# A change to a kernel

A Trainium2 kernel in raw Bass. Each change is traced through the code before it is run; then its result is given, and at the end why.

## The inputs

From the reference program:

~~~python
D_MODEL = 1024
BATCH = 1
SEQ = 256
DEPTH = 1
N_HEADS = 16
HEAD_DIM = 64
ATTN_WIDTH = N_HEADS * HEAD_DIM
MOBA_BLOCK = 256
MOBA_TOPK = 3
MOBA_QBLOCK = 32
SSD_EXPAND = 2
SSD_INNER = SSD_EXPAND * D_MODEL
SSD_HEAD_DIM = 64
SSD_HEADS = SSD_INNER // SSD_HEAD_DIM
SSD_GROUPS = 8
SSD_STATE = 128
SSD_CONV = 4
SSD_CHUNK = 256
SSD_GN = SSD_GROUPS * SSD_STATE
SSD_CONV_CH = SSD_INNER + 2 * SSD_GN
PEER_HEADS = 8
PEER_NKEYS = 128
PEER_EXPERTS = PEER_NKEYS * PEER_NKEYS
PEER_QDIM = 256
PEER_TOPK = 16
PEER_TBLOCK = 128
N_BRANCH = 2
EPS = 1e-6
IN_COLS = 3 * ATTN_WIDTH + SSD_INNER + SSD_CONV_CH + SSD_HEADS + N_BRANCH * D_MODEL
DEPTH_2 = 2
GRID_W = 64
CTX_LEN = 256
NA_HEADS = 8
NA_HEAD_DIM = 64
NA_WIDTH = NA_HEADS * NA_HEAD_DIM
NA_KH = 8
NA_KW = 16
HG_HEADS = 4
HG_KEY_DIM = 128
HG_VAL_DIM = 128
HG_KEY = HG_HEADS * HG_KEY_DIM
HG_VAL = HG_HEADS * HG_VAL_DIM
HG_CHUNK = 32
D_FF = 2816
CONV_W = 3
N_EVEN = (DEPTH_2 + 1) // 2
N_ODD = DEPTH_2 // 2
def setup_inputs(seed=0):
    out = dict(first_inputs(seed))
    for name, value in second_inputs(seed + 1).items():
        if name != "x":
            out[name + "_2"] = value
    return out
def setup_inputs(seed=0):
    import zlib
    import numpy as np
    out = dict(_drawn_inputs(seed))
    spreads = {}
    factors = {'norm1_g': 2.905,
     'q_norm_g': 8.0,
     'k_norm_g': 8.0,
     'conv_b': 3.471,
     'ssd_norm_g': 4.97,
     'norm2_g': 8.0,
     'ctx_2': 2.689,
     'norm_mix_w_2': 5.177,
     'norm_ffn_w_2': 6.795,
     'na_rpb_2': 8.0,
     'hg_lb_logits_2': 8.0,
     'hg_norm_w_2': 8.0,
     'od_conv_b_2': 64.0,
     'ffn_conv_b_2': 8.0,
     'final_norm_w_2': 8.149,
     'd_skip': 3.729}
    for name, (base, spread) in spreads.items():
        noise = np.random.default_rng([zlib.crc32(name.encode()), seed]).standard_normal(out[name].shape)
        drawn = base * np.exp(spread * noise) if base else spread * noise
        out[name] = __import__('jax').numpy.asarray(drawn.astype(out[name].dtype))
    for name, factor in factors.items():
        out[name] = (out[name] * factor).astype(out[name].dtype)
    return out
~~~

## The kernel

This version passes the check below. Parts that the changes do not touch are left out, as marked.

~~~python
import numpy as np
import concourse.bass as bass
from concourse import mybir
from contextlib import ExitStack
NRAW = 7
NSPLIT = 4
AHEAD = 3
NMOD = 4
LATER = 2
PC = {}
def _columns():
    at = 0
# ... lines 13 to 29 left out
    def wait_ge(self, sem, n):
        if n > self.passed.get(id(sem), 0):
            self.passed[id(sem)] = n
            self.e.wait_ge(sem, n)
class Chain:
    def __init__(self, sem):
        self.sem, self.n = sem, 0
    def up(self):
        self.n += 1
        return self.sem
class Banks:
# ... lines 41 to 57 left out
    def full(self, key, units):
        b, _ = self.use[key]
# ... lines 60 to 70 left out
class Stream:
    def __init__(self, m, S):
        self.m, self.S = m, S
        self.units, self.at, self.rank, self.split, self.low = [], {}, {}, [], []
        self.kinds, self.nlow = "V", {"V": 0, "G": 0}
        self.done, self.free, self.nused, self.marks, self.mods = {}, {}, 0, {}, []
    def add(self, key, w, at, c0, width, whole=False):
# ... lines 78 to 80 left out
        if not whole:
            kind = self.kinds[len(self.split) % len(self.kinds)]
# ... lines 83 to 109 left out
def build(nc, D, out):
# ... lines 111 to 116 left out
    X = mybir.AxisListType.X
    es = ExitStack()
    with es:
# ... lines 120 to 136 left out
        with ExitStack() as part:
            with ExitStack() as plain_:
                arp = sb(plain_, "arenap", [128, 128 * 256])
            har = [sb(part, f"arenar{i}", [128, 32, 256], f32r) for i in range(4)]
            scp, hh = sb(part, "scp", [128, 8 * 256]), sb(part, "hh", [128, 4, 256], f32r)
        with ExitStack() as part:
            J2, sc2, x2t = sb(part, "J2", [128, 4, 128]), sb(part, "sc2", [128, 9 * 256]), sb(part, "x2", [128, 8, 256])
            with ExitStack() as layer:
                xch, xcl = sb(layer, "xch", [128, 8, 256], f32r), sb(layer, "xcl", [128, 8, 256], f32r)
                ar2 = sb(layer, "arena2", [128, 107 * 256])
            with ExitStack() as layer:
                xfh, xfl = sb(layer, "xfh", [128, 22, 256], f32r), sb(layer, "xfl", [128, 22, 256], f32r)
                ar3 = sb(layer, "arena3", [128, 64 * 256])
        spill = nc.dram_tensor("x_scratch", (128, 2048), f32, kind="Internal").ap().rearrange("p (a b) -> p a b", b=256)
        ps = [es.enter_context(nc.psum_tensor(f"ps{i}", [128, 512], f32)) for i in range(8)]
        S = Sems(nc, es)
        B = Banks(ps, S)
        W = Stream(m, S)
        XA, XB, XC, XF = (xah, xal), (xbh, xbl), (xch, xcl), (xfh, xfl)
        def pc(name, i=0, n=1):
            return pcol[:, PC[name] + i:PC[name] + i + n]
        def view(t, off, a, b):
            return t[:, int(off * 256):int(off * 256) + a * b].rearrange("p (a b) -> p a b", b=b)
        def flat(x):
            return x.rearrange("p a b -> p (a b)")
        def pair(P):
            return P[:, :].rearrange("p (a b) -> p a b", b=256)
        def md(l, o, k, c=0):
            return modc[:, l, o + k, c:c + 1]
        ident, iota = cst[:, 0, :], cst[:, 1, :]
        eps, onesc, cc, g8, nA = small[:, 63:64], small[:, 62:63], small[:, 40:56], small[:, 20:28], small[0:64, 2:3]
        J1024, J256, J128, B64 = (J1[:, i, :] for i in range(4))
        K1024, K128 = J2[:, 0, :], J2[:, 2, :]
        xT, hbuf, sq1, sqo = view(ar1, 0, 8, 256), view(ar1, 8, 8, 256), view(ar1, 16, 8, 256), view(ar1, 34, 8, 256)
        acc1 = sc1[:, 5 * 256:7 * 256]
        qT, kT, vtm = view(ar1, 16, 8, 256), view(ar1, 24, 8, 256), view(ar1, 32, 2, 1024)
        hrw, hs2, hrs = view(ar1, 40, 2, 512), view(ar1, 44, 2, 512), view(ar1, 48, 2, 512)
        dist = view(ar1, 40, 1, 384)[:, 0, :]
        aS, aP, aT = view(ar1, 41.5, 2, 384), view(ar1, 44.5, 4, 384), view(ar1, 50.5, 2, 384)
        ast = view(sc1, 0, 4, 8)
        xbcT = view(ar1, 58, 32, 256)
        dtw = view(ar1, 94.25, 4, 256)
        dU, dE, dDT, dAC = (dtw[0:64, i, :] for i in range(4))
        smask = view(ar1, 16, 1, 384)[:, 0, :]
        ya, gas = view(ar1, 26, 8, 256), [ar1[:, o * 256:o * 256 + 512] for o in (56, 90)]
        dac, cbm = view(sc1, 3, 2, 64), view(sc1, 0, 2, 384)
        acs, pick = dec[0:64, 0, :], dec[0:64, 1, 0:32]
        xsT, BT, CT, xdt = view(ar1, 58, 16, 256), view(ar1, 74, 8, 256), view(ar1, 82, 8, 256), view(ar1, 34, 2, 2048)
        zT, y2s = view(ar1, 8, 4, 512), view(ar1, 18, 4, 512)
        Ls = [ar1[:, o * 256:(o + 6) * 256].rearrange("p (h c) -> p h c", h=4) for o in (50, 93)]
        mix, gs = view(ar1, 18, 4, 512), view(ar1, 8, 4, 512)
        HA = view(arp, 0, 128, 256)
        pq, sco = view(arp, 64, 16, 256), arp[:, 80 * 256:96 * 256].rearrange("p (t s h k) -> p t s h k", t=2, s=2, h=8)
        accp = scp[:, 4 * 256:6 * 256]
        wrk = view(arp, 96, 4, 128)
        v16 = arp[:, 98 * 256:100 * 256].rearrange("p (t s h k) -> p t s h k", t=2, s=2, h=8)
        i16 = arp[:, 100 * 256:102 * 256].bitcast(u32).rearrange("p (t s h k) -> p t s h k", t=2, s=2, h=8)
        if16 = arp[:, 102 * 256:104 * 256].rearrange("p (t s h k) -> p t s h k", t=2, s=2, h=8)
        cand = arp[:, 104 * 256:120 * 256].rearrange("p (t h c) -> p t h c", t=2, h=8)
        cw = view(arp, 120, 2, 256)
        sv = arp[:, 122 * 256:123 * 256].rearrange("p (t h k) -> p t h k", t=2, h=8)
        pos = arp[:, 123 * 256:124 * 256].bitcast(u32)
        posv = pos.rearrange("p (t h k) -> p t h k", t=2, h=8)
# ... lines 200 to 206 stand in the diff
        minus = view(scp, 7, 1, 256)[:, 0, :]
        accz, accq = scp[:, 512:1024], scp[:, 0:512]
        x2 = x2t[:, :, :]
        hm = view(sc2, 6.5, 2, 128)
        xc, sqx, nbuf = view(ar2, 0, 8, 256), view(ar2, 8, 8, 256), view(ar2, 16, 8, 256)
        nq, nk_, nv = view(ar2, 92, 4, 256), view(ar2, 96, 4, 512), view(ar2, 16, 4, 512)
        hq, hv, hg = view(ar2, 0, 4, 256), view(ar2, 4, 4, 512), view(ar2, 12, 4, 256)
        kk = ar2[:, 16 * 256:32 * 256].rearrange("p (d h t) -> p d h t", d=2, h=4)
        lf = ar2[:, 32 * 256:48 * 256].rearrange("p (d h t) -> p d h t", d=2, h=4)
        QE, KE, KD, KC = (ar2[:, o * 256:(o + 8) * 256].rearrange("p (d n) -> p d n", d=2) for o in (48, 56, 64, 72))
        W1, W2, W3 = (ar2[:, o * 256:(o + 4) * 256] for o in (80, 84, 88))
        M1, M2, ebt = view(sc2, 0, 1, 256)[:, 0, :], view(sc2, 1, 1, 256)[:, 0, :], view(sc2, 6, 2, 32)
        L0, L1 = pc("lb", 0, 8), pc("lb", 8, 8)
        lb, oml, le = view(sc2, 4, 1, 8)[:, 0, :], view(sc2, 4.25, 1, 8)[:, 0, :], view(sc2, 4.5, 2, 8)
        bias = view(ar2, 24, 16, 256)
        nP, nT, nst = view(ar2, 80, 4, 512), [ar2[:, o * 256:o * 256 + 512] for o in (88, 90, 0, 2)], view(sc2, 5, 4, 4)
        kct, kdt, attT = view(ar2, 40, 16, 128), view(ar2, 72, 16, 128), view(ar2, 64, 16, 128)
        SS = ar2[:, 56 * 256:64 * 256].rearrange("p (d n h v) -> p d n h v", d=2, n=2, h=4)
        oT, sq4, on = view(ar2, 40, 4, 256), view(ar2, 44, 2, 512), view(ar2, 64, 2, 512)
        acch, sqb = sc2[:, 2 * 256:4 * 256], view(sc2, 0, 8, 256)
        hb, accf = view(ar3, 1, 8, 256), ar3[:, 10 * 256:12 * 256]
        fcv = view(ar3, 16, 4, 256)
        cu = ar3[:, 20 * 256:20 * 256 + 8 * 258].rearrange("p (a b) -> p a b", b=258)
        ogc, oyc = view(ar3, 29, 8, 256), view(ar3, 45, 8, 256)
        def v4(x):
            return x.rearrange("p (h t) -> p h t", t=256)
        def c32(x):
            return x.rearrange("p (c w) -> p c w", w=32)
        def both(l, c):
            return 2 if l == 0 and c < 4 else 1
        CHUNKS = [(1, c) for c in range(12)] + [(0, c) for c in range(12)]
        MO = {"so": CHUNKS[:4], "pv": [(0, c) for c in (0, 4, 1, 5, 2, 6, 3, 7, 8, 9, 10, 11)], "ff": CHUNKS[4:12]}
        MODN = {lc: n for n, lc in enumerate(MO["so"] + MO["pv"] + MO["ff"])}
        ACCS = {"so": (acc1, sc1[:, 0:512]), "pv": (accp, accq), "ff": (accf, ar3[:, 12 * 256:14 * 256])}
        MODS = {"so": [ar1[:, o * 256:o * 256 + 1024] for o in (58, 62, 66, 70)],
                "pv": [modv[:, n, :] for n in range(NMOD)],
                "ff": [ar3[:, o * 256:o * 256 + 1024] for o in (37, 41, 54, 58)]}
        BESIDE = [([("z", 1)], []), ([("z", 2)], [("ga", 0)]), ([("z", 3)], []), ([("z", 4)], [("ga", 1)]),
                  ([("z", 5)], [("ga", 2)]), ([("z", 6)], []), ([("z", 7)], [("ga", 3)]), ([("gs", 0)], [("gs", 1)]),
# ... lines 246 to 252 stand in the diff
        for n, chunk in enumerate(MO["pv"]):
            blocks = 13 if both(*chunk) == 2 else 8 if n < 8 else 10
            STEPS.update(at + blocks * q // 5 for q in range(5))
            at += blocks
        def gated_tokens(n):
            return min(max(8 * (n - FIRST), 0), 256)
        def src_of(w, at, c0, width):
            return D[w][at, :, c0:c0 + width] if not isinstance(at, tuple) else D[w][at[0], at[1], :, c0:c0 + width]
        def weave(main, filler):
            for _ in main:
                next(filler, None)
            for _ in filler:
                pass
        def run(steps):
            for _ in steps:
                pass
        VROWS, QUARTERS = (0, 3, 6, 9), [("ek", 3), ("hg", 0), ("hg", 1)]
        NORMS = ["n1", "n2", "nc", "l0", "f0", "od", "f1", "fin"]
        RES = {"n2": 0, "l0": 3, "f0": 7, "od": 10, "f1": 13, "fin": 16}
        root2, rstd, root8, rstd8 = small[:, 36:38], small[:, 38:40], small[:, 4:12], small[:, 12:20]
        def step_of(name, what, k):
            return S["norm_" + what], 8 * NORMS.index(name) + k + 1
        SUMMED = ["n1", "n2", "nc", "l0", "f0", "od", "f1", "fin"]
        WHOLE = ["nc", "l0"]
        def summed(name):
            return S["norm_sum"], SUMMED.index(name) + 1
        def scaled_by(name, k):
            return (S["norm_y"], 7 * NORMS.index(name) + k + 1) if k < 7 else B.is_empty((name, "row"))
        def beside(steps, other):
            while True:
                next(other, None)
                if next(steps, steps) is steps:
                    return
                yield
        def pe(e):
            t = Eng(e)
            mm, tp = nc.tensor.matmul, nc.tensor.transpose
            LOW, HIGH = range(4), range(4, 8)
            def product(o, w0, w1, x0, x1, start, stop, skip=False):
                mm(o, w0, x0, start=start, stop=False, skip_group_check=skip)
                mm(o, w0, x1, start=False, stop=False, skip_group_check=skip)
                return mm(o, w1, x0, start=False, stop=stop, skip_group_check=skip)
            def unit(key, w, at, c0, width, cols):
                i = W.add(key, w, at, c0, width)
                t.wait_ge(*W.ready(i))
                return i, *(v.rearrange("p (k c) -> p k c", c=cols) for v in (W.hi(i), W.lo(i)))
            def take(key, ids=range(8)):
                P = B.take(key, ids)
                t.wait_ge(*B.before(key))
                return P
            def tile(key, w, c, nk, x, need, ids=range(8), between=iter(())):
                P = take(key, ids)
                for half in range(2):
                    for k in range(0, nk, 8):
                        n = min(8, nk - k)
                        i, hi, lo = unit((key, half, k), w, c + half, k * 128, n * 128, 128)
                        for q in range(n):
# ... lines 310 to 334 left out
            def quarters(key, w, c, xs=None):
                P = take(key)
                for n, half in enumerate((1, 0) if xs else (0, 1)):
# ... lines 338 to 340 left out
                    for k in range(8):
                        last = product(P[:, half * 256:half * 256 + 256], hi[:, k, :], lo[:, k, :], x[0][:, k, :], x[1][:, k, :],
                                       k == 0, k == 7)
                        if k == 3:
                            yield
# ... lines 346 to 350 left out
                    yield
# ... lines 352 to 361 left out
            def rows(key, w, c0, xs, ids=range(8)):
                P = [take((key, n), ids) for n in range(len(xs))]
                for u in range(4):
# ... lines 365 to 375 left out
                    yield
                W.done[i] = B.is_full((key, len(xs) - 1))
                yield
            def keep(P, n, start=True):
                for _ in range(n):
# ... lines 381 to 392 left out
            def row(name, ids=range(8), idle=0):
# ... lines 394 to 396 left out
                for tt in range(2):
                    last = mm(P[:, tt * 128:tt * 128 + 128], rstd[:, tt:tt + 1].to_broadcast([128, 128]), ident, start=True, stop=True)
# ... lines 399 to 451 left out
            def modulation(stage, ids=range(8)):
# ... lines 453 to 460 left out
                for n, (l, c) in enumerate(MO[stage]):
                    for k in range(4):
# ... lines 463 to 465 left out
                        yield
                    yield
# ... lines 468 to 564 left out
            def group_mean(g):
                if g >= 2:
# ... lines 567 to 571 left out
                    yield
            for g in range(10):
                if g < 8:
# ... lines 575 to 578 left out
                    for hp in range(2):
                        P = take(("ac", g, hp))
                        for a in range(2):
                            h = 4 * g + 2 * hp + a
                            last = mm(P[:, a * 256:a * 256 + 256], pick[:, h:h + 1].to_broadcast([64, 128]), acs,
# ... lines 584 to 599 left out
                        last = mm(P[b0:b0 + 64, c0 + 128:c0 + 256], xdt[:, 1, h * 64:h * 64 + 64], L[:, 256:384], start=False,
                                  stop=True)
                    last.then_inc(B.full(("yo", g - 1), len(W.units)), 1)
                for name, i in BESIDE[g][1]:
                    tile((name, i), "w_" + name, 2 * i, 8, XA, had)
            mo = modulation("so", HIGH)
            def group(k):
                t.wait_ge(S["y_x"], k + 1)
            for i in range(4):
                tile(("so", i), "w_so", 2 * i, 16, XB, group, between=mo)
            def mixed(k):
                t.wait_ge(S["mix_x"], k // 2 + 1)
            for i in range(4):
                (tile if i < 3 else last_two)(("out", i), "w_out", 2 * i, 8, XA, mixed, between=mo)
            W.mark("spill")
            stat("n2", J1024, sqo)
            def n2(k):
                t.wait_ge(*step_of("n2", "x", k))
            for i in range(8):
                if i == 0:
                    first_tiles((("pq", 0), "w_pq", 0), (("pq", 1), "w_pq", 2), XA, slices("n2"), HIGH)
                    next(mo, None)
                    next(mo, None)
                elif i > 1:
                    tile(("pq", i), "w_pq", 2 * i, 8, XA, n2, HIGH, mo)
            run(mo)
            both_keys = [W.add(("keys", s), "keys", s, 0, 1024, whole=True) for s in range(2)]
            for hf in range(2):
                for s, u in enumerate(both_keys):
                    wk = W.raw(u)
                    for tt in range(2):
                        key = ("ks", s, tt, hf)
                        P = take(key, HIGH)
                        t.wait_ge(*B.is_empty(("pq", 3 + 4 * hf)))
                        t.wait_ge(*W.loaded(u))
                        for a in range(4):
                            h = 4 * hf + a
                            last = mm(P[:, a * 128:a * 128 + 128], pq[:, 2 * h + s, tt * 128:tt * 128 + 128],
                                      wk[:, h * 128:h * 128 + 128], start=True, stop=True)
                        last.then_inc(B.full(key, len(W.units)), 1)
                        W.free[u] = B.is_full(key)
            def expert_in(key, i0):
                P = take(key, HIGH if i0 >= 2 * (TURNS - 3) else range(8))
                for half in range(2):
                    i, hi, lo = unit(("pu", i0 + half), "pu", i0 + half, 0, 1024, 128)
                    for k in range(8):
                        last = product(P[:, half * 256:half * 256 + 256], hi[:, k, :], lo[:, k, :], XA[0][:, k, :], XA[1][:, k, :],
                                       k == 0, k == 7)
                    if half == 0:
                        last.then_inc(W.used(i), 1)
                last.then_inc(B.full(key, len(W.units)), 1)
                W.done[i] = B.is_full(key)
            def gate(g):
                P = take(("gate", g))
                o, o2 = ones1[g % 2], ones2[:, g % 2]
                t.wait_ge(S["one_a"], g + 1)
                t.wait_ge(S["one_v"], g + 1)
                t.wait_ge(S["one_g"], g + 1)
# ... lines 658 to 667 stand in the diff
                        P = take(("list", s))
                        t.wait_ge(S["gw"], 1)
                        for tt in range(2):
                            last = tp(P[:, tt * 128:tt * 128 + 128], src[:, tt * 128:tt * 128 + 128], ident)
                        last.then_inc(B.full(("list", s), len(W.units)), 1)
                for g in gates_in(n):
                    gate(g)
            Y = [take(("y", j), LOW) for j in range(4)]
            def expert_out(n):
                i, hi, lo = unit(("pv", n), "pv", n, 0, 1024, 1024)
                t.wait_ge(S["h_lo"], n + 1)
                for d in range(8):
                    c = slice(d * 128, d * 128 + 128)
                    o = Y[d // 2][:, (d % 2) * 256:(d % 2) * 256 + 256]
                    last = product(o, hi[:, 0, c], lo[:, 0, c], hh[:, n % 4, :], har[n // 32][:, n % 32, :], n == 0 and d % 2 == 0, n == 127,
                                   skip=True)
                    if n == 127 and d % 2:
                        last.then_inc(B.full(("y", d // 2), len(W.units)), 1)
                if n < 127:
                    last.then_inc(W.used(i), 1)
                else:
                    W.done[i] = B.is_full(("y", 3))
            mo = modulation("pv", HIGH)
            for i in range(128):
                expert_out(i)
                if i in STEPS:
                    next(mo, None)
                if i in (65, 71, 77, 83):
                    W.mark(f"layer{(i - 65) // 6}")
                if i == CTX + 12:
                    t.wait_ge(S["ld_J2"], 16)
                    mean("nc", K1024, sqx, HIGH)
                if i == CTX + 18:
                    row("nc", HIGH)
            run(mo)
            def l0(k):
                t.wait_ge(*step_of("l0", "x", k))
            def l0c(k):
                t.wait_ge(*step_of("l0", "x", k))
                t.wait_ge(*step_of("nc", "x", 7))
            F = [unit((("f", i), 0), "ev_f", i, 0, 1024, 128) for i in range(2)]
            P4 = [take(("f", i), HIGH) for i in range(2)]
            def beside_context(n, ks):
                i, hi, lo = F[n]
                t.wait_ge(*step_of("nc", "x", 7))
                for k in ks:
                    product(P4[n][:, 256:512], hi[:, k, :], lo[:, k, :], XC[0][:, k, :], XC[1][:, k, :], k == 0, k == 7, skip=True)
            beside_context(0, range(8))
            beside_context(1, range(8))
            mean("l0", K1024, sqx, HIGH, units=W.at[("pv", 127)] + 1)
            F += [unit((("f", i), 0), "ev_f", i, 0, 1024, 128) for i in (2, 3)]
            P4.append(take(("f", 2), LOW))
            beside_context(2, range(4))
            row("l0", HIGH)
            beside_context(2, range(4, 8))
            P4.append(take(("f", 3), LOW))
            beside_context(3, range(8))
# ... lines 725 to 740 left out
            tile(("eq", 0), "ev_q", 0, 8, XA, l0)
# ... lines 742 to 749 left out
            tile(("eq", 1), "ev_q", 2, 8, XA, l0)
            def scored(m):
                j, qt = m // 2, m % 2
                P = [take(("ns", 2 * m + a)) for a in range(2)]
                t.wait_ge(*B.is_empty(("eq", j // 2)))
# ... lines 755 to 781 left out
            def recurrence():
                t.wait_ge(S["decays"], 2)
                for s, src in enumerate((KC, KD)):
                    for d in range(2):
                        for hf in range(2):
# ... lines 787 to 791 left out
                            yield
                for d in range(2):
                    for hf in range(2):
# ... lines 795 to 799 left out
                        yield
                for d in range(2):
# ... lines 802 to 808 left out
                    yield
# ... lines 810 to 817 left out
                yield
# ... lines 819 to 857 left out
            W.kinds = "G"
# ... lines 859 to 873 left out
            W.kinds = "VG"
# ... lines 875 to 906 left out
            W.kinds = "V"
# ... lines 908 to 914 left out
                first_tiles((("up", l, 0), "ff_up", 44 * l), (("up", l, 1), "ff_up", 44 * l + 2), XA, slices(f"f{l}"))
                for i in range(1, 22):
                    if i > 1:
                        tile(("up", l, i), "ff_up", 44 * l + 2 * i, 8, XA, normed)
# ... lines 919 to 944 left out
        def act(e):
# ... lines 946 to 1144 left out
            for n in range(TURNS):
                T = gated_tokens(n)
                if n == TURNS - 1:
                    halves(W.after(B.units["u", n], 2))
                if n >= TURNS - 2:
                    high(2 * (n - TURNS + 2))
                    high(2 * (n - TURNS + 2) + 1)
# ... lines 1152 to 1159 left out
                if n == FIRST - 2:
                    a.wait_ge(S["gw_sub"], 1)
                    put(gw3, gw3, ACT.Exp).then_inc(S["gw_exp"], 1)
                if n == FIRST - 1:
# ... lines 1164 to 1191 left out
            def tile_out(name, i):
                P = bank((name, i))
                if name == "eq":
# ... lines 1195 to 1202 left out
            def decays():
                for d in range(2):
                    a.wait_ge(S["lf"], 4 * d + 4)
                    put(lf[:, d], lf[:, d], ACT.Ln).then_inc(S["ln"], 1)
                    yield
                    a.wait_ge(S["cum"], d + 1)
                    put(ebt[:, d, :].unsqueeze(2), c32(W1)[:, :, 31:32], ACT.Exp).then_inc(S["ebt"], 1)
                    yield
# ... lines 1211 to 1216 left out
                    yield
                    a.wait_ge(S["crest"], d + 1)
                    put(W2, W2, ACT.Exp).then_inc(S["ec"], 1)
                    yield
                    yield
            def others():
                for i in range(4, 8):
                    forget(i)
                    yield
                for u in range(4):
                    halves(W.at[("hi", "w", u)] + 1 + AHEAD)
                    yield
# ... lines 1229 to 1231 left out
                yield
                for i in range(3):
                    tile_out("ek", i)
                    yield
                tile_out("eq", 1)
            for i in range(4):
                forget(i)
            tile_out("eq", 0)
# ... lines 1240 to 1357 left out
        def dve(e):
            v = Eng(e)
            own = Chain(S["dve"])
            tt_, ts, stt = nc.vector.tensor_tensor, nc.vector.tensor_scalar, nc.vector.scalar_tensor_tensor
            recip, scan, copy, fill = nc.vector.reciprocal, nc.vector.tensor_tensor_scan, nc.vector.tensor_copy, nc.vector.memset
            made = [0]
            def lows(n):
                while made[0] < len(W.split) and W.split[made[0]] < n:
                    s = made[0]
                    i = W.split[s]
                    if W.low[s][0] == "V":
# ... lines 1369 to 1400 left out
            def scaled(name, k, x, g, buf):
                P = B[(name, "row")]
                v.wait_ge(*B.is_full((name, "row")))
                stt(buf[:, k, :], x[:, k, :], g, P[:, 0:256], ALU.mult, ALU.mult).then_inc(
# ... lines 1405 to 1408 left out
            def shifted_lo(name, k, buf, dst, add):
                v.wait_ge(*step_of(name, "h", k))
                stt(dst[1][:, k], buf[:, k], add, dst[0][:, k].bitcast(f32), ALU.add, ALU.subtract).then_inc(S["norm_x"], 1)
# ... lines 1412 to 1429 left out
            def gain(n, l, o, c, g, sem):
                chunks_in(l, o)
                stt(mab[:, n, :], modc[:, l, o:o + 8, c], 1.0, pc(g, 8 * l, 8), ALU.add, ALU.mult).then_inc(sem, 1)
            def modulation(stage):
                v.wait_ge(S["cc"], 1)
                late = []
                def columns(l, c):
                    n2 = both(l, c)
                    m4 = modc[:, l, 4 * c:4 * c + 4, 0:n2]
                    for z in range(n2):
                        key = (("mod", "modz")[z], l, c)
                        v.wait_ge(*B.is_full(key))
                        nc.vector.tensor_reduce(m4[:, :, z], B[key][:, :].rearrange("p (m r) -> p m r", r=128), X, ALU.add).then_inc(
# ... lines 1443 to 1446 left out
                    tt_(m4, m4, pc("adab", 48 * l + 4 * c, 4).unsqueeze(2).to_broadcast([128, 4, n2]), ALU.add).then_inc(
                        B.empty(("mod", l, c)), 1)
                for l, c in MO[stage]:
                    n2, at, acc = both(l, c), [None, None], acc_of(stage, l, c)
                    for k in range(4):
# ... lines 1452 to 1454 left out
                        for kk in range(2):
                            for z in range(n2):
# ... lines 1457 to 1463 left out
                                else:
                                    v.wait_ge(*at[z])
                                    stt(dst, wv[:, kk, :], by, dst, ALU.mult, ALU.add).then_inc(step[0], 1)
# ... lines 1467 to 1469 left out
                        yield
                    late.append((l, c))
                    yield
# ... lines 1473 to 1487 left out
            def head(i):
# ... lines 1489 to 1491 left out
                if i < 4:
                    for j in (2 * i, 2 * i + 1):
                        c = slice(256 * (j % 2), 256 * (j % 2) + 256)
                        last = stt(qT[:, j, :], hrw[:, i % 2, c], g8[:, j:j + 1], hrs[:, i % 2, c], ALU.mult, ALU.mult)
                else:
                    last = stt(flat(kT[:, 2 * (i - 4):2 * (i - 4) + 2, :]), hrw[:, i % 2, :], pc("kg"), hrs[:, i % 2, :], ALU.mult,
# ... lines 1498 to 1507 left out
            def conv(i):
                P, at = B[("xbc", i)], [None, None]
                for k in (2, 1, 0):
                    for a in range(2):
# ... lines 1512 to 1515 left out
                        stt(y, P[:, a * 256:a * 256 + 256 - d], pc("convw", 32 * k + j), y, ALU.mult, ALU.add).then_inc(
                            B.empty(("xbc", i)) if end else own.up(), 1)
                        at[a] = (own.sem, own.n)
            for h in range(18):
                p, odd = divmod(h, 2)
                if h < 16 and not odd:
                    for n in (h, h + 1):
# ... lines 1523 to 1526 left out
                        slope = float(2.0 ** (-0.5 * (n + 1)))
# ... lines 1528 to 1551 left out
            stt(dDT, dU, 0.0, dE, ALU.max, ALU.add).then_inc(own.up(), 1)
# ... lines 1553 to 1562 left out
            for tt in range(2):
                for q in range(4):
                    P = bank(("xd", tt, q))
                    tt_(xdt[:, tt, q * 512:q * 512 + 512].rearrange("p (h d) -> p h d", d=64),
                        P[:, :].rearrange("p (h d) -> p h d", d=64),
                        dac[:, tt, 8 * q:8 * q + 8].unsqueeze(2).to_broadcast([128, 8, 64]), ALU.mult).then_inc(
# ... lines 1569 to 1575 left out
            for g in range(10):
                first, second = BESIDE[g]
# ... lines 1578 to 1593 left out
                if g >= 2:
# ... lines 1595 to 1599 left out
                    for half in range(2):
                        j, yh = 2 * (g - 2) + half, y[:, 256 * half:256 * half + 256]
                        stt(yh, yh, pc("ssdg", j), z[:, 0:256], ALU.mult, ALU.mult).then_inc(S["gn_y"], 1)
                for key in first:
                    lows(B.units[key] + AHEAD)
                if 1 <= g < 9:
                    y, z = y2s[:, (g - 1) % 4, :], zT[:, (g - 1) % 4, :]
                    P = bank(("yo", g - 1))
                    for a in range(2):
                        j = 2 * (g - 1) + a
                        last = stt(y[:, 256 * a:256 * a + 256], xsT[:, j, :], pc("dskip", j), P[:, a * 256:a * 256 + 256],
# ... lines 1611 to 1621 left out
                if g < 8:
                    v.wait_ge(*B.is_empty(("cb", g)))
                    v.wait_ge(S["l_exp"], g + 1)
                    tt_(L, L, cbm[:, g % 2, :].unsqueeze(1).to_broadcast([128, 4, 384]), ALU.mult).then_inc(S["decayed"], 1)
# ... lines 1626 to 1645 left out
                tt_(mix[:, i, :], P[:, :], gs[:, i, :], ALU.mult).then_inc(B.empty(("so", i)), 1)
                v.wait_ge(*B.is_empty(("so", i)))
                v.wait_ge(S["ga"], i + 1)
                tt_(mix[:, i, :], mix[:, i, :], flat(ya[:, 2 * i:2 * i + 2, :]), ALU.add).then_inc(S["mix"], 1)
                if i:
                    mixed_lo(i - 1)
            mixed_lo(3)
            for i in range(4):
                key = ("out", i)
                if i < 3:
                    beside_units(key, 8)
                else:
                    lows(W.at[key, 0, 0] + 1 + AHEAD)
                    next(mo, None)
                sums("n2", sqo, i)
                for a in range(2):
                    k, P = 2 * i + a, bank(key) if i < 3 else half_bank(key, a)
                    tt_(xT[:, k, :], P[:, 256 * (a * (i < 3)):256 * (a * (i < 3)) + 256], xT[:, k, :], ALU.add).then_inc(
                        B.empty((key, a)) if i == 3 else B.empty(key) if a else S["res"], 1)
            norm("n2", xT, lambda k: pc("norm2", k), hbuf, XA)
            for i in range(8):
                beside_units(("pq", i), 8)
                lows(B.units[("pq", i)] + AHEAD)
            run(mo)
            def top16(src, work, vals, idx):
                nc.vector.max(vals[:, 0:8], src).then_inc(own.up(), 1)
                v.wait_ge(own.sem, own.n)
                nc.vector.max_index(idx[:, 0:8], vals[:, 0:8], src)
                nc.vector.match_replace(work, vals[:, 0:8], src, -3.0e38).then_inc(own.up(), 1)
                v.wait_ge(own.sem, own.n)
                nc.vector.max(vals[:, 8:16], work).then_inc(own.up(), 1)
                v.wait_ge(own.sem, own.n)
                nc.vector.max_index(idx[:, 8:16], vals[:, 8:16], work).then_inc(own.up(), 1)
            def choose():
                v.wait_ge(*B.is_empty(("ks", 1, 1, 1)))
                n = 0
                for tt in range(2):
                    for s in range(2):
                        for h in range(8):
                            top16(sco[:, tt, s, h, :], wrk[:, h % 4, :], v16[:, tt, s, h, :], i16[:, tt, s, h, :])
                            n += 1
                            if n % 2 == 0:
                                yield
                v.wait_ge(own.sem, own.n)
                copy(if16.rearrange("p t s h k -> p (t s h k)"), i16.rearrange("p t s h k -> p (t s h k)")).then_inc(own.up(), 1)
                for tt in range(2):
                    for h in range(8):
                        tt_(cand[:, tt, h, :].rearrange("p (a b) -> p a b", b=16),
                            v16[:, tt, 0, h, :].unsqueeze(2).to_broadcast([128, 16, 16]),
                            v16[:, tt, 1, h, :].unsqueeze(1).to_broadcast([128, 16, 16]), ALU.add).then_inc(own.up(), 1)
                        v.wait_ge(own.sem, own.n)
                        top16(cand[:, tt, h, :], cw[:, h % 2, :], sv[:, tt, h, :], posv[:, tt, h, :])
                        yield
                hiu, lou = isel[:, 0, :].bitcast(u32), isel[:, 1, :].bitcast(u32)
                v.wait_ge(own.sem, own.n)
                ts(hiu, pos, 4, None, ALU.logical_shift_right).then_inc(own.up(), 1)
                ts(lou, pos, 15, None, ALU.bitwise_and).then_inc(own.up(), 1)
# ... lines 1703 to 1720 stand in the diff
                v.wait_ge(own.sem, own.n)
                recip(small[:, 20:36], small[:, 4:20]).then_inc(own.up(), 1)
                v.wait_ge(own.sem, own.n)
                tt_(gw3, gw3, small[:, 20:36].unsqueeze(2).to_broadcast([128, 16, 16]), ALU.mult).then_inc(S["gw"], 1)
                for s in range(3):
                    v.wait_ge(*B.is_full(("list", s)))
                    copy(lists[:, s, :], B[("list", s)][:, 0:256]).then_inc(B.empty(("list", s)), 1)
                for s in range(3):
                    v.wait_ge(*B.is_empty(("list", s)))
                ts(minus, lists[:, 0, :], -1.0, None, ALU.mult).then_inc(S["minus"], 1)
                yield
            ch = choose()
            def one_hots(g):
                o2 = ones2[:, g % 2]
                if g >= 2:
                    v.wait_ge(*B.is_full(("gate", g - 2)))
                for a in range(4):
                    tk = 4 * g + a
                    last = ts(o2[:, a, :], iota, lists[:, 1, tk:tk + 1], lists[:, 2, tk:tk + 1], ALU.is_equal, ALU.mult)
                last.then_inc(S["one_v"], 1)
            def spread(g, n):
                done = 2 * n + 2
                Pv = B[("gate", g)][:, :].rearrange("p (t i) -> p i t", i=128)
                h4 = HA[:, 0:done, 4 * g:4 * g + 4]
                v.wait_ge(*B.is_full(("gate", g)))
                tt_(h4, Pv[:, 0:done, :], h4, ALU.mult).then_inc(S["gate_v"], 1)
            def low(n):
                v.wait_ge(S["h_hi"], n + 1)
                tt_(har[n // 32][:, n % 32, :], HA[:, n, :], hh[:, n % 4, :].bitcast(f32), ALU.subtract).then_inc(S["h_lo"], 1)
                if n >= 4:
                    lows(W.at[("pv", n - 3)] + 1 + AHEAD)
            for n in range(TURNS):
                T = gated_tokens(n)
                if n >= TURNS - 2:
# ... lines 1755 to 1761 stand in the diff
                    one_hots(0)
                    one_hots(1)
                if gates_in(n):
                    v.wait_ge(*((S["u_plain"], n - FIRST) if T else B.is_empty(("u", n))))
                for g in gates_in(n):
                    spread(g, n)
                    if g + 2 < 64:
                        one_hots(g + 2)
                if T:
                    two = HA[:, 2 * n:2 * n + 2, 0:T]
                    v.wait_ge(S["u_gelu"], n - FIRST)
                    tt_(two, pair(B[("u", n)])[:, :, 0:T], two, ALU.mult).then_inc(B.empty(("u", n)), 1)
            mo = modulation("pv")
            v.wait_ge(*B.is_full(("gate", 63)))
            for i in range(128):
                if i >= 4:
                    low(i)
                if i in STEPS:
                    next(mo, None)
                if i == CTX + 6:
                    gain(0, 0, 8, 0, "nmix", own.up())
                    gain(1, 0, 8, 1, "nmix", own.up())
                    chunks_in(0, 0)
                if i in (CTX + 8, CTX + 9, CTX + 10):
                    halved("nc", sqx, i - CTX - 8)
                if i == CTX + 17:
                    rms("nc")
                k, odd = divmod(i - CTX - 23, 2)
                if 0 <= k < 8 and not odd:
                    scaled("nc", k, xc, mab[:, 1, k:k + 1], nbuf)
                if 0 <= k - 1 < 8 and odd:
                    shifted_lo("nc", k - 1, nbuf, XC, md(0, 0, k - 1, 1))
            run(mo)
            lows(W.at[("pv", 127)] + 1 + AHEAD)
            v.wait_ge(S["ld_x2"], 32)
            for j in range(4):
                P = B[("y", j)]
                v.wait_ge(*B.is_full(("y", j)))
                for a in range(2):
                    k = 2 * j + a
                    tt_(x2[:, k, :], P[:, a * 256:a * 256 + 256], x2[:, k, :], ALU.add).then_inc(B.empty(("y", j)) if a else S["res"], 1)
            for step in range(3):
                halved("l0", sqx, step)
            lows(W.at[("f", 3), 0] + 1)
            norm_shifted("l0", x2, lambda k: mab[:, 0, k:k + 1], nbuf, XA, 0, 0)
            tt_(lb, L0, L1, ALU.max).then_inc(own.up(), 1)
            v.wait_ge(own.sem, own.n)
            tt_(le[:, 0, :], L0, lb, ALU.subtract).then_inc(S["lb_sub"], 1)
            tt_(le[:, 1, :], L1, lb, ALU.subtract).then_inc(S["lb_sub"], 1)
            v.wait_ge(S["lb_exp"], 1)
            tt_(oml, le[:, 0, :], le[:, 1, :], ALU.add).then_inc(own.up(), 1)
            v.wait_ge(own.sem, own.n)
            recip(oml, oml).then_inc(own.up(), 1)
            v.wait_ge(own.sem, own.n)
            tt_(lb, le[:, 0, :], oml, ALU.mult).then_inc(own.up(), 1)
            v.wait_ge(own.sem, own.n)
            ts(oml, lb, -1.0, 1.0, ALU.mult, ALU.add).then_inc(own.up(), 1)
            fill(M1, 1.0).then_inc(own.up(), 1)
            fill(M2, 1.0)
            v.wait_ge(own.sem, own.n)
# ... lines 1822 to 1830 left out
            def decays():
                for d in range(2):
                    L, K = lf[:, d, :, 0:256], kk[:, d, :, 0:256]
                    bt = c32(W1)[:, :, 31:32]
                    yield
# ... lines 1836 to 1841 left out
                    tt_(c32(W2), bt.to_broadcast([128, 32, 32]), c32(W1), ALU.subtract).then_inc(S["rest"] if d == 0 else own.up(), 1)
# ... lines 1843 to 1847 left out
                    yield
# ... lines 1849 to 1853 left out
                    yield
# ... lines 1855 to 1862 left out
                    if d == 0:
                        last = tt_(v4(W2), v4(W1)[:, :, 255:256].to_broadcast([128, 4, 256]), v4(W1), ALU.subtract)
# ... lines 1865 to 1867 left out
                    yield
                    v.wait_ge(S["ec"], d + 1)
                    tt_(v4(KC[:, d, :]), v4(W2), K, ALU.mult).then_inc(S["decays"], 1)
                    yield
            def others():
                for i in range(4, 8):
                    forget(i)
                    yield
                for u in range(4):
                    lows(W.at[("hi", "w", u)] + 1 + AHEAD)
                    yield
                yield
                for i in range(3):
                    lows(B.units[("ek", i)] + AHEAD)
                    yield
                lows(B.units[("eq", 1)] + AHEAD)
            for i in range(4):
                forget(i)
            lows(B.units[("eq", 0)] + AHEAD)
# ... lines 1887 to 1890 left out
            def biased(m):
                j, qt = m // 2, m % 2
                for a in range(2):
# ... lines 1894 to 1898 left out
                    nc.vector.tensor_reduce(nst[:, n % 4, 0:1], P[:, :], X, ALU.max, negate=True).then_inc(S["n_max"], 1)
# ... lines 1900 to 1906 left out
            def attention(d, hf):
                P = bank(("at", d, hf))
                nc.vector.copy_predicated(attT[:, d * 8 + hf * 4:d * 8 + hf * 4 + 4, :],
                                          hm[:, d, :].bitcast(i32).unsqueeze(1).to_broadcast([128, 4, 128]),
# ... lines 1911 to 1926 left out
            for n in range(8):
                if n < 7:
                    for d in range(2):
# ... lines 1930 to 1935 left out
                        tt_(s1, s0, ebt[:, d, :].rearrange("p (h c) -> p h c", c=8)[:, :, c:c + 1].to_broadcast([128, 4, 128]),
# ... lines 1937 to 1949 left out
            for tt in range(2):
                v.wait_ge(S["o_sq"], tt + 1)
                nc.vector.tensor_reduce(small[:, 20 + 4 * tt:24 + 4 * tt], sq4[:, tt, :].rearrange("p (h v) -> p h v", v=128), X,
# ... lines 1953 to 1957 left out
            for tt in range(2):
                v.wait_ge(*B.is_full(("o", tt)))
                tt_(on[:, tt, :].rearrange("p (h v) -> p h v", v=128), B[("o", tt)][:, :].rearrange("p (h v) -> p h v", v=128),
                    rstd8[:, 4 * tt:4 * tt + 4].unsqueeze(2).to_broadcast([128, 4, 128]), ALU.mult).then_inc(B.empty(("o", tt)), 1)
            lows(B.units[("os", 1)] + AHEAD)
            for h in range(4):
                v.wait_ge(*((S["hg_silu"], 1) if h < 2 else B.is_empty(("hg", 1))))
                v.wait_ge(*B.is_full(("os", h // 2)))
                stt(oT[:, h, :], B[("os", h // 2)][:, 256 * (h % 2):256 * (h % 2) + 256], pc("hgn", h), hg[:, h, :], ALU.mult,
# ... lines 1967 to 1974 left out
            def residual(name, keys, l, o, beside=()):
                for i in range(4):
# ... lines 1977 to 1983 left out
                    for a in range(2):
                        k, P = 2 * i + a, half_bank(keys[i], a) if two else bank(keys[i])
                        c = 0 if two else 256 * a
                        stt(x2[:, k, :], P[:, c:c + 256], md(l, o, k), x2[:, k, :], ALU.mult, ALU.add).then_inc(
# ... lines 1988 to 1990 left out
            def ffn(l, after):
# ... lines 1992 to 1998 left out
                for i in range(22):
# ... lines 2000 to 2007 left out
                    stt(y[:, 1:256], P[:, 0:255], pc("ffw", 66 * l + i), y[:, 1:256], ALU.mult, ALU.add).then_inc(own.up(), 1)
                    v.wait_ge(own.sem, own.n)
                    stt(y[:, 0:255], P[:, 1:256], pc("ffw", 66 * l + 44 + i), y[:, 0:255], ALU.mult, ALU.add).then_inc(S["g_cv"], 1)
# ... lines 2011 to 2022 left out
            for i in range(4):
# ... lines 2024 to 2032 left out
                for tap in (1, 0, 2):
                    for a in range(2):
# ... lines 2035 to 2038 left out
                        else:
                            v.wait_ge(*at[a])
                            stt(y, src, pc("odw", 8 * tap + k), y, ALU.mult, ALU.add).then_inc(own.up(), 1)
# ... lines 2042 to 2059 left out
        def pool(e):
            p = Eng(e)
            made = [0]
            def lows(n):
                while made[0] < len(W.split) and W.split[made[0]] < n:
                    s = made[0]
                    i = W.split[s]
                    if W.low[s][0] == "G":
# ... lines 2068 to 2070 left out
            def one_hot(g):
                if g >= 2:
                    p.wait_ge(*B.is_full(("gate", g - 2)))
                for a in (1, 2, 3):
                    last = nc.gpsimd.tensor_scalar(ones1[g % 2][:, a, :], iota, lists[:, 0, 4 * g + a:4 * g + a + 1], None, ALU.is_equal)
                last.then_inc(S["one_g"], 1)
            for n in range(TURNS):
                lows(B.units[("u", n)] + AHEAD)
                if n == FIRST - 1:
# ... lines 2080 to 2086 left out
        def sp(e):
# ... lines 2088 to 2094 left out
            first = {"so": B.is_empty(("yo", 7)), "pv": B.is_full(("u", TURNS - 1)), "ff": (S["cat_h"], 4)}
            mods = list(enumerate(W.mods))
            for i, unit in enumerate(W.units):
                while mods and mods[0][1][0] + LATER <= i:
                    n, (_, stage, src) = mods.pop(0)
                    s.wait_ge(*first[stage])
# ... lines 2101 to 2139 left out
        def _(e):
            pe(e)
        @block.scalar
        def _(e):
            act(e)
        @block.vector
        def _(e):
            dve(e)
        @block.gpsimd
        def _(e):
            pool(e)
        @block.sync
        def _(e):
# ... lines 2153 to 2188 left out
    up = [i["ffn_w_up_2"][l].reshape(1024, 2, 22, 128).transpose(0, 2, 1, 3).reshape(1024, 5632) for l in range(2)]
# ... lines 2190 to 2259 left out
~~~

## The check

Each version is built for the chip and then run in the instruction-level simulator with its race detector on. The run must end, and the outputs must be finite and agree with the reference within bounds. A version can fail by a data race, a semaphore race, a deadlock, NaN or inf, wrong values, a read of memory that it has not written, or a refusal by the build. The simulator fills memory that was never written with NaN and refuses most reads of bytes that still belong to an earlier tile.

## Change 1, to the kernel above

~~~diff
--- before.py
+++ after.py
@@ -200,7 +200,7 @@
         posh, posl, isel = arp[:, 124 * 256:125 * 256], arp[:, 125 * 256:126 * 256], view(arp, 126, 2, 256)
         gw = arp[:, 96 * 256:97 * 256].rearrange("p (t h k) -> p t h k", t=2, h=8)
         sv3, gw3 = sv.rearrange("p t h k -> p (t h) k"), gw.rearrange("p t h k -> p (t h) k")
-        eq, lists = view(arp, 80, 128, 16), view(scp, 0, 3, 256)
+        eq, lists = view(arp, 80, 16, 256), view(scp, 0, 3, 256)
         tables = (isel[:, 0, :], isel[:, 1, :], gw.rearrange("p t h k -> p (t h k)"))
         ones2 = scp[:, 768:768 + 1024].rearrange("p (r a b) -> p r a b", r=2, a=4)
         ones1 = [hh[:, q:q + 2, :].rearrange("p a b -> p (a b)").rearrange("p (a b) -> p a b", b=128) for q in (0, 2)]
@@ -246,7 +246,7 @@
                   ([], [("gs", 2)]), ([("gs", 3)], [])]
         def acc_of(stage, l, c):
             return ACCS[stage][1 if both(l, c) == 2 or (stage == "pv" and c in (8, 10)) or (stage != "pv" and c % 2) else 0]
-        FIRST, TURNS = 29, 64
+        FIRST, TURNS, PICK = 29, 64, 17
         def gates_in(n):
             return [g for g in (2 * (n - FIRST), 2 * (n - FIRST) + 1) if 0 <= g < 64]
         STEPS, CTX, at = set(), 80, 2
@@ -658,10 +658,8 @@
                 for a in range(4):
                     last = mm(P[:, a * 128:a * 128 + 128], o[:, a, :].bitcast(f32), o2[:, a, :], start=True, stop=True)
                 last.then_inc(B.full(("gate", g), len(W.units)), 1)
-            W.kinds = "G"
             for n in range(TURNS):
-                if n == FIRST + 1:
-                    W.kinds = "V"
+                W.kinds = "G" if n < PICK else "V"
                 expert_in(("u", n), 2 * n)
                 if n == FIRST - 1:
                     for s, src in enumerate(tables):
@@ -1703,18 +1701,23 @@
                 v.wait_ge(own.sem, own.n)
                 copy(posh, hiu).then_inc(own.up(), 1)
                 copy(posl, lou).then_inc(own.up(), 1)
+                both_pos = arp[:, 124 * 256:126 * 256].rearrange("p (s n) -> p s n", s=2)
                 for tt in range(2):
-                    for s, p in ((0, posh), (1, posl)):
+                    v.wait_ge(own.sem, own.n)
+                    p2 = both_pos[:, :, tt * 128:tt * 128 + 128]
+                    first = if16[:, tt].rearrange("p s h k -> p (s h) k")
+                    for j in range(16):
+                        last = stt(eq[:, j, :].rearrange("p (s n) -> p s n", s=2), p2, float(j),
+                                   first[:, :, j:j + 1].to_broadcast([128, 16, 16]), ALU.is_equal, ALU.mult)
+                    last.then_inc(own.up(), 1)
+                    for n in (8, 4, 2):
                         v.wait_ge(own.sem, own.n)
-                        e4 = eq.rearrange("p (h k) j -> p h k j", k=16)
-                        p3 = p[:, tt * 128:tt * 128 + 128].rearrange("p (h k) -> p h k", k=16)
-                        for j in range(16):
-                            last = stt(e4[:, :, :, j], p3, float(j), if16[:, tt, s, :, j:j + 1].to_broadcast([128, 8, 16]),
-                                       ALU.is_equal, ALU.mult)
-                        last.then_inc(own.up(), 1)
-                        v.wait_ge(own.sem, own.n)
-                        nc.vector.tensor_reduce(isel[:, s, tt * 128:tt * 128 + 128], eq, X, ALU.add).then_inc(own.up(), 1)
-                        yield
+                        tt_(eq[:, 0:n], eq[:, 0:n], eq[:, n:2 * n], ALU.add).then_inc(own.up(), 1)
+                    v.wait_ge(own.sem, own.n)
+                    tt_(isel[:, :, tt * 128:tt * 128 + 128], eq[:, 0, :].rearrange("p (s n) -> p s n", s=2),
+                        eq[:, 1, :].rearrange("p (s n) -> p s n", s=2), ALU.add).then_inc(own.up(), 1)
+                    yield
+                v.wait_ge(own.sem, own.n)
                 tt_(gw3, sv3, sv3[:, :, 0:1].to_broadcast([128, 16, 16]), ALU.subtract).then_inc(S["gw_sub"], 1)
                 v.wait_ge(S["gw_exp"], 1)
                 nc.vector.tensor_reduce(small[:, 4:20], gw3, X, ALU.add).then_inc(own.up(), 1)
@@ -1755,7 +1758,7 @@
                     low(2 * (n - TURNS + 2))
                     low(2 * (n - TURNS + 2) + 1)
                 lows(B.units[("u", n)] + AHEAD)
-                for _ in range(2 - n % 2):
+                for _ in range(2):
                     next(ch, None)
                 if n == FIRST - 3:
                     run(ch)
~~~

### Trace

1. The diff, hunk by hunk.
 - Views: `eq` goes from `view(arp, 80, 128, 16)` (2048 floats, columns 80 to 88 in units of 256) to `view(arp, 80, 16, 256)` (4096 floats, 80 to 96).
 - Constants: `PICK = 17` is added beside `FIRST = 29`, `TURNS = 64`.
 - `pe`: `W.kinds` is "G" for turns below 17 and "V" from turn 17. Before, it was "G" through turn 29 and "V" from 30.
 - `choose`: four one-hot and reduce passes (per tt, per s) become two passes. Each has 16 `stt` on both s, a tree of adds, and an add into `isel`. Four yields become two. One wait is added before the `gw_sub` subtract.
 - `dve` turn loop: `next(ch)` is called twice in every turn, instead of 2, 1, 2, 1.

2. Does the larger `eq` hit live bytes? `sco` lies at 80 to 96, exactly the same columns. Its last reader is `top16(sco[...])` in the first part of `choose`. The `cand` part reads only `v16`. `gw` starts at 96, `v16` at 98, `if16` at 102, `posh` at 124. The expert values of `HA` rows 80 to 95 belong to turns 40 to 47, and the gates write these rows from turn 29 on. `choose` is forced to end at DVE turn 26, so it comes earlier. The enlarged view covers dead data only.

3. Are the positions and values right? `both_pos` is `arp` 124 to 126, which is `posh` then `posl`. `p2` is [128, 2, 128] with order (s, h k). `if16[:, tt]` merges to (s h), k, and `first[:, :, j:j+1]` is broadcast over 16, which is the same order of 256 elements. For each position one j in 0..15 matches, so one of 16 planes is nonzero. Adds with n = 8, 4, 2 reduce 16 to 2 planes, and the last add writes `isel[:, :, tt*128...]`. The sum has one nonzero term, so the result equals the old one.

4. Operand shapes of the new `stt`: output and in0 are [128, 2, 128], in1 is [128, 16, 16]. Each has 256 elements per partition. Whether the builder wants equal shapes is not shown by any printed line, and the Trainium skill does not say. This remains an open risk, not a finding.

5. Same-engine ordering in `choose`. The Trainium skill's Vector engine page warns that the DRAIN does not make a same-engine read-after-write safe. After `copy(posh...)` and `copy(posl...)` the tt loop opens with `v.wait_ge(own.sem, own.n)`. The 16 `stt` write disjoint planes, and the last one increments; the DVE queue is strict FIFO. Each tree add has a wait in front. For tt = 1 the opening wait covers the read of `eq` by the previous add. The removed waits are all replaced. `gw` (over the old `wrk`) is written after another wait. No race shows here.

6. When does each segment of `choose` run? The first loop has 32 `top16` with a yield every second one: 16 yields. The `cand` loop gives 16, for 32. The new tt loop gives 2, for 34. Call 35 therefore runs the `gw_sub` subtract, then `v.wait_ge(S["gw_exp"], 1)`, then `v.wait_ge(*B.is_full(("list", s)))`.
 Turn 0 makes calls 1 and 2, turn 8 calls 17 and 18, turn 16 calls 33 and 34. Turn 17 makes call 35. DVE thus reaches `gw_exp` in turn 17.

7. Who satisfies those waits? ACT has `if n == FIRST - 2: a.wait_ge(S["gw_sub"], 1)` and the `Exp` that increments `gw_exp`, in ACT turn 27. PE has `if n == FIRST - 1:`, turn 28, after `expert_in(("u", n), 2 * n)`: it waits `S["gw"]` and transposes the tables, which fills ("list", s). So DVE stays in call 35 until PE has issued turns 17 to 28.

8. How did the old code survive this? There, 16 + 16 + 4 = 36 yields, so call 37 held the waits. Calls made through turn 23 were 24 * 3 / 2 = 36, and turn 24 made 37 and 38. DVE also stalled in turn 24 until PE turn 28. All `pu` units of turns up to 29 had kind "G", so the Pool loop made their low halves: `if W.low[s][0] == "G"` in `pool`. PE could go through the expert units of turn 28 without DVE's low halves.

9. Who makes the low halves now? `W.kinds` is set before `expert_in`, and `add` takes `kind = self.kinds[len(self.split) % len(self.kinds)]`. With "V" every split unit of turns 17 and later goes to DVE, whose `lows` takes only `W.low[s][0] == "V"`. Pool takes only "G". Turn n adds two units, `("pu", 2n)` and `("pu", 2n+1)`.

10. How far has DVE come before it stalls? In turn 17 it first runs `lows(B.units[("u", 17)] + AHEAD)`. `B.units` stands for the unit count when u17 was marked full, so the bound admits three units beyond turn 17: both of turn 18 and the first of turn 19. The second unit of turn 19, `pu` 39, needs `lows` of DVE turn 18. That call stands after call 35 in DVE program order.

11. Can PE pass turn 19? `unit` does `t.wait_ge(*W.ready(i))` and then uses `lo` as an operand. The body of `ready` is left out, but the low half must be ready for `product(..., w1, x0)`. PE waits at `pu` 39 for DVE. Even if the look-ahead were a few units off, turn 28 uses `pu` 56 and 57, which are about 20 units past turn 17.

12. Could another path free it? The `gw_exp` that DVE waits for comes only in ACT turn 27. The ACT lines that evacuate u18 to u26 are left out, so ACT's progress cannot be traced fully. It does not matter: even with `gw_exp` granted, DVE waits `B.is_full(("list", 0))`, filled by PE only after `expert_in(("u", 28), 56)`. PE cannot finish turn 19 without DVE's low half. The cycle is PE at `pu` 39, to DVE turn 18 `lows`, to DVE call 35, to PE turn 28.

13. Could `choose` avoid the wait in turn 17? `for _ in range(2): next(ch, None)` is unconditional, and the later `run(ch)` at turn 26 would stall too. If call 35 were reached only there, `pu` units of turns 28 and beyond the look-ahead would still be "V", so the stall does not depend on the count being off by one.

14. Remaining places: `gates_in`, `one_hots` and the `pv` stage lie after the stall and are unchanged.

15. Weighing: the new addresses, waits and values hold. The unequal `stt` shapes are a possible refusal, unsupported by a printed rule. The cycle follows from static program order on each queue and holds on every schedule. The forecast is a deadlock, with DVE in `choose` and PE at the low half of a turn 19 expert unit.

Verdict before the run: it deadlocks (chance of passing: 4 in 100).

### Result

The version deadlocked.

~~~text
DeadlockException: Deadlock detected!
simulate(): machine quiescent with 60 timeline(s) still parked — deadlock:
  core 0 I-18451: parked on SemWait { wait: SyncWait { sync_type: semaphore, id: 108, ant_name: Some("s_full1"), wait_mode: sem_ge_imm, wait_value: Some(22), wait_reg: None }, receive_overhead_ns: 8 }
  core 0 I-22631: parked on SemWait { wait: SyncWait { sync_type: semaphore, id: 179, ant_name: Some("s_gw_exp"), wait_mode: sem_ge_imm, wait_value: Some(1), wait_reg: None }, receive_overhead_ns: 7 }
  core 0 I-25882: parked on SemWait { wait: SyncWait { sync_type: semaphore, id: 110, ant_name: Some("s_empty3"), wait_mode: sem_ge_imm, wait_value: Some(22), wait_reg: None }, receive_overhead_ns: 35 }
[cut]
~~~

## Trying a fix

Steps 8 to 13 found it: I-22631, waiting for `s_gw_exp` at 1, is `choose` on DVE in turn 17; the cut message omits the rest. A repair can park `choose` after `gw_sub` and resume it once DVE turn 27 has supplied the low halves of PE turn 28.

~~~diff
--- before.py
+++ after.py
@@ -1717,7 +1717,9 @@
                     tt_(isel[:, :, tt * 128:tt * 128 + 128], eq[:, 0, :].rearrange("p (s n) -> p s n", s=2),
                         eq[:, 1, :].rearrange("p (s n) -> p s n", s=2), ALU.add).then_inc(own.up(), 1)
-                    yield
+                    if tt == 0:
+                        yield
                 v.wait_ge(own.sem, own.n)
                 tt_(gw3, sv3, sv3[:, :, 0:1].to_broadcast([128, 16, 16]), ALU.subtract).then_inc(S["gw_sub"], 1)
+                yield
                 v.wait_ge(S["gw_exp"], 1)
                 nc.vector.tensor_reduce(small[:, 4:20], gw3, X, ALU.add).then_inc(own.up(), 1)
@@ -1759,7 +1761,7 @@
                     low(2 * (n - TURNS + 2) + 1)
                 lows(B.units[("u", n)] + AHEAD)
-                for _ in range(2):
+                for _ in range(2 if n < PICK else 0):
                     next(ch, None)
-                if n == FIRST - 3:
+                if n == FIRST - 2:
                     run(ch)
                     one_hots(0)
~~~

The 34 calls through turn 16 now end just after `gw_sub`. DVE makes `pu` 56, 57 and 58 ready before it resumes in turn 27, so PE can reach the list transposes of turn 28, and ACT already has `gw_sub`. The gates start only in turn 29. The left-out order of high halves in ACT, and slot reuse in the stream, remain the risk; it looks small, since those waits no longer depend on the parked part. Chance of passing: 87 in 100.

The patched version passed the check.

The patched version passed in the simulator and was not run on a chip. The pass bears out the parking of `choose` after `gw_sub` and its resumption in DVE turn 27. The left-out order of high halves in ACT and the left-out slot reuse in the stream stayed guesses, though the run did not block on either. The patch cures the cycle and keeps kind "V" from turn 17. It gives up starting the rest of `choose`, and the first two `one_hots`, before turn 27. Neither the new yield nor the new turn was tested alone.

## Why change 1 failed

The deciding rule comes from the code: each engine issues its waits in program order, so work that stands after a wait cannot help to satisfy it. Before the change, kind "G" through turn 29 left those low halves to Pool, so a DVE stopped in `choose` held up none of them. A chip would hang too, since the debugging page of the Trainium skill lists unsatisfiable semaphore waits as a cause of hangs.

The trace in hindsight. The forecast was right, and by the right cause. Step 6 decided the turn (call 35, turn 17), and steps 10 to 12 closed the cycle. The parked `s_gw_exp` wait bears out DVE's place; PE's wait at `pu` 39 is likely only. Step 13 holds when recounted: a first stall at turn 26 would still leave `pu` 57 unmade. The patched version resumes one turn later, when the `lows` call of turn 27 has already covered it.

Step 4's doubt about the `stt` shapes is settled for this check: the failing version built and simulated, and the patched version keeps those lines and passes. Step 3 should say that at most one plane is nonzero, since the matched index can itself be 0; its conclusion stands. Step 11 rested on the left-out body of `ready`. Step 12 noted the left-out ACT lines but did not rest on them: it closed the cycle through the ("list", 0) wait, whose lines are printed.

To carry over. When operand preparation moves to another engine, or a generator's yields and calls change, recount the turn in which that engine meets each blocking wait. Then check that it has already made every operand that the signalling engine needs to reach its increment.
